# Last expert's down projection split over two PSUM banks and two evacuating engines, with the final normalisation reordered

A Trainium2 kernel in raw Bass, reviewed for correctness before it was run.

## The reference

~~~python
import jax, jax.numpy as jnp
from jax import lax
import numpy as np
D_MODEL = 1024
BATCH = 1
SEQ = 256
DEPTH = 1
GRID_W = 64
NA_HEADS = 8
NA_HEAD_DIM = 64
NA_ROWS = 8
NA_COLS = 16
SWA_Q_HEADS = 8
SWA_KV_HEADS = 2
SWA_HEAD_DIM = 64
SWA_WINDOW = 128
SWA_BLOCK = 128
ROPE_THETA = 10000.0
N_EXPERTS = 32
TOP_K = 4
D_FF_EXPERT = 1024
SWIGLU_LIMIT = 7.0
SWIGLU_ALPHA = 1.702
EXPERT_BLOCK = 256
RMS_EPS = 1e-5
NA_WIDTH = NA_HEADS * NA_HEAD_DIM
SWA_Q_WIDTH = SWA_Q_HEADS * SWA_HEAD_DIM
SWA_KV_WIDTH = SWA_KV_HEADS * SWA_HEAD_DIM
IN_SIZES = (NA_WIDTH, NA_WIDTH, NA_WIDTH, SWA_Q_WIDTH, SWA_KV_WIDTH, SWA_KV_WIDTH, D_MODEL, D_MODEL)
D_IN = sum(IN_SIZES)
IN_SPLITS = tuple(int(v) for v in np.cumsum(IN_SIZES)[:-1])
kernel_name = 'hybrid_natten_swa_moe_encoder'
def rmsnorm(x, g):
    xf = x.astype(jnp.float32)
    y = xf * lax.rsqrt(jnp.mean(xf * xf, axis=-1, keepdims=True) + RMS_EPS)
    return (y * g.astype(jnp.float32)).astype(x.dtype)
def rope(x, pos):
    half = x.shape[-1] // 2
    inv_freq = ROPE_THETA ** (-jnp.arange(half, dtype=jnp.float32) / half)
    ang = pos.astype(jnp.float32)[:, None] * inv_freq[None, :]
    cos = jnp.cos(ang)[None, :, None, :]
    sin = jnp.sin(ang)[None, :, None, :]
    xf = x.astype(jnp.float32)
    x1, x2 = xf[..., :half], xf[..., half:]
    return jnp.concatenate([x1 * cos - x2 * sin, x2 * cos + x1 * sin], axis=-1).astype(x.dtype)
def neighborhood_attention(q, k, v, rpb):
    b, s, h, dh = q.shape
    rows = s // GRID_W
    kr = min(NA_ROWS, rows)
    scale = dh ** -0.5
    qg = q.reshape(b, rows, GRID_W, h, dh)
    kg = k.reshape(b, rows, GRID_W, h, dh)
    vg = v.reshape(b, rows, GRID_W, h, dh)
    col = np.arange(GRID_W)
    cstart = np.clip(col - NA_COLS // 2, 0, GRID_W - NA_COLS)
    cidx = cstart[:, None] + np.arange(NA_COLS)[None, :]
    rpb_c = rpb[:, :, cidx - col[:, None] + NA_COLS - 1]
    def one_row(r):
        rs = jnp.clip(r - kr // 2, 0, rows - kr)
        kw = lax.dynamic_slice_in_dim(kg, rs, kr, axis=1)[:, :, cidx]
        vw = lax.dynamic_slice_in_dim(vg, rs, kr, axis=1)[:, :, cidx]
        qr = lax.dynamic_index_in_dim(qg, r, axis=1, keepdims=False)
        sc = jnp.einsum('bchd,bicjhd->bhcij', qr, kw).astype(jnp.float32) * scale
        dr = rs + jnp.arange(kr) - r + NA_ROWS - 1
        bias = jnp.take(rpb_c, dr, axis=1).transpose(0, 2, 1, 3)
        sc = sc + bias[None].astype(jnp.float32)
        p = jax.nn.softmax(sc.reshape(b, h, GRID_W, kr * NA_COLS), axis=-1)
        p = p.reshape(b, h, GRID_W, kr, NA_COLS).astype(v.dtype)
        return jnp.einsum('bhcij,bicjhd->bchd', p, vw)
    out = lax.map(one_row, jnp.arange(rows))
    return out.transpose(1, 0, 2, 3, 4).reshape(b, s, h * dh)
def sliding_window_gqa(q, k, v, sinks):
    b, s, hq, dh = q.shape
    hkv = k.shape[2]
    grp = hq // hkv
    nb = s // SWA_BLOCK
    scale = dh ** -0.5
    pad = ((0, 0), (SWA_BLOCK, SWA_BLOCK), (0, 0), (0, 0))
    kp = jnp.pad(k, pad).reshape(b, nb + 2, SWA_BLOCK, hkv, dh)
    vp = jnp.pad(v, pad).reshape(b, nb + 2, SWA_BLOCK, hkv, dh)
    kband = jnp.concatenate([kp[:, :-2], kp[:, 1:-1], kp[:, 2:]], axis=2)
    vband = jnp.concatenate([vp[:, :-2], vp[:, 1:-1], vp[:, 2:]], axis=2)
    qb = q.reshape(b, nb, SWA_BLOCK, hkv, grp, dh)
    sc = jnp.einsum('bnqkgd,bnjkd->bkgnqj', qb, kband).astype(jnp.float32) * scale
    qpos = jnp.arange(SWA_BLOCK)[:, None]
    koff = jnp.arange(3 * SWA_BLOCK)[None, :] - SWA_BLOCK
    rel_ok = jnp.abs(koff - qpos) <= SWA_WINDOW
    kabs = jnp.arange(nb)[:, None] * SWA_BLOCK + koff
    in_seq = (kabs >= 0) & (kabs < s)
    mask = rel_ok[None, :, :] & in_seq[:, None, :]
    sc = jnp.where(mask[None, None, None], sc, -jnp.inf)
    sink = sinks.astype(jnp.float32).reshape(1, hkv, grp, 1, 1, 1)
    m = jnp.maximum(jnp.max(sc, axis=-1, keepdims=True), sink)
    e = jnp.exp(sc - m)
    p = (e / (jnp.sum(e, axis=-1, keepdims=True) + jnp.exp(sink - m))).astype(v.dtype)
    o = jnp.einsum('bkgnqj,bnjkd->bnqkgd', p, vband)
    return o.reshape(b, s, hq * dh)
def moe_clamped_swiglu(h, w_router, b_router, w1, b1, w2, b2):
    b, s, d = h.shape
    t = b * s
    xt = h.reshape(t, d)
    logits = (xt @ w_router + b_router).astype(jnp.float32)
    top_v, top_i = lax.top_k(logits, TOP_K)
    gates = jax.nn.softmax(top_v, axis=-1)
    n_assign = t * TOP_K
    e_id = top_i.reshape(n_assign).astype(jnp.int32)
    tok = jnp.arange(n_assign, dtype=jnp.int32) // TOP_K
    wts = gates.reshape(n_assign)
    order = jnp.argsort(e_id, stable=True)
    e_sorted = e_id[order]
    counts = jnp.bincount(e_id, length=N_EXPERTS)
    start = jnp.cumsum(counts) - counts
    padded = (counts + EXPERT_BLOCK - 1) // EXPERT_BLOCK * EXPERT_BLOCK
    pend = jnp.cumsum(padded)
    pstart = pend - padded
    dest = pstart[e_sorted] + jnp.arange(n_assign, dtype=jnp.int32) - start[e_sorted]
    n_rows = n_assign + N_EXPERTS * EXPERT_BLOCK
    n_blk = n_rows // EXPERT_BLOCK
    row_tok = jnp.full((n_rows,), t, jnp.int32).at[dest].set(tok[order])
    row_w = jnp.zeros((n_rows,), jnp.float32).at[dest].set(wts[order])
    blk_exp = jnp.minimum(jnp.searchsorted(pend, jnp.arange(n_blk) * EXPERT_BLOCK, side='right'), N_EXPERTS - 1)
    x_ext = jnp.concatenate([xt, jnp.zeros((1, d), xt.dtype)], axis=0)
    def expert_block(args):
        rows, ex = args
        xb = x_ext[rows]
        gu = xb @ w1[ex] + b1[ex]
        gate = jnp.minimum(gu[:, :D_FF_EXPERT], SWIGLU_LIMIT)
        up = jnp.clip(gu[:, D_FF_EXPERT:], -SWIGLU_LIMIT, SWIGLU_LIMIT)
        glu = gate * jax.nn.sigmoid(gate * SWIGLU_ALPHA)
        return ((up + 1.0) * glu) @ w2[ex] + b2[ex]
    yb = lax.map(expert_block, (row_tok.reshape(n_blk, EXPERT_BLOCK), blk_exp))
    contrib = yb.reshape(n_rows, d).astype(jnp.float32) * row_w[:, None]
    y = jax.ops.segment_sum(contrib, row_tok, num_segments=t + 1)[:t]
    return y.reshape(b, s, d).astype(h.dtype)
def setup_inputs(seed: int = 0) -> dict:
    key = jax.random.key(seed)
    ks = jax.random.split(key, 18)
    f32 = jnp.float32
    def nrm(k, shape, scale):
        return jax.random.normal(k, shape, f32) * scale
    return {
        'x': nrm(ks[0], (BATCH, SEQ, D_MODEL), 1.0),
        'norm1_g': 1.0 + nrm(ks[1], (DEPTH, D_MODEL), 0.02),
        'w_in': nrm(ks[2], (DEPTH, D_MODEL, D_IN), D_MODEL ** -0.5),
        'b_in': nrm(ks[3], (DEPTH, D_IN), 0.02),
        'na_rpb': nrm(ks[4], (DEPTH, NA_HEADS, 2 * NA_ROWS - 1, 2 * NA_COLS - 1), 0.5),
        'swa_sinks': nrm(ks[5], (DEPTH, SWA_Q_HEADS), 1.0),
        'w_up_a': nrm(ks[6], (DEPTH, NA_WIDTH, D_MODEL), NA_WIDTH ** -0.5),
        'w_up_b': nrm(ks[7], (DEPTH, SWA_Q_WIDTH, D_MODEL), SWA_Q_WIDTH ** -0.5),
        'w_out': nrm(ks[8], (DEPTH, D_MODEL, D_MODEL), D_MODEL ** -0.5),
        'norm2_g': 1.0 + nrm(ks[9], (DEPTH, D_MODEL), 0.02),
        'w_router': nrm(ks[10], (DEPTH, D_MODEL, N_EXPERTS), D_MODEL ** -0.5),
        'b_router': nrm(ks[11], (DEPTH, N_EXPERTS), 0.01),
        'w1': nrm(ks[12], (DEPTH, N_EXPERTS, D_MODEL, 2 * D_FF_EXPERT), D_MODEL ** -0.5),
        'b1': nrm(ks[13], (DEPTH, N_EXPERTS, 2 * D_FF_EXPERT), 0.02),
        'w2': nrm(ks[14], (DEPTH, N_EXPERTS, D_FF_EXPERT, D_MODEL), D_FF_EXPERT ** -0.5),
        'b2': nrm(ks[15], (DEPTH, N_EXPERTS, D_MODEL), 0.02),
        'final_g': 1.0 + nrm(ks[16], (D_MODEL,), 0.02),
    }
def reference(x, norm1_g, w_in, b_in, na_rpb, swa_sinks, w_up_a, w_up_b, w_out,
              norm2_g, w_router, b_router, w1, b1, w2, b2, final_g):
    b, s, _ = x.shape
    pos = jnp.arange(s, dtype=jnp.int32)
    for l in range(DEPTH):
        h = rmsnorm(x, norm1_g[l])
        proj = h @ w_in[l] + b_in[l]
        qa, ka, va, qb, kb, vb, ga, gb = jnp.split(proj, IN_SPLITS, axis=-1)
        oa = neighborhood_attention(
            qa.reshape(b, s, NA_HEADS, NA_HEAD_DIM),
            ka.reshape(b, s, NA_HEADS, NA_HEAD_DIM),
            va.reshape(b, s, NA_HEADS, NA_HEAD_DIM),
            na_rpb[l])
        ob = sliding_window_gqa(
            rope(qb.reshape(b, s, SWA_Q_HEADS, SWA_HEAD_DIM), pos),
            rope(kb.reshape(b, s, SWA_KV_HEADS, SWA_HEAD_DIM), pos),
            vb.reshape(b, s, SWA_KV_HEADS, SWA_HEAD_DIM),
            swa_sinks[l])
        merged = jax.nn.sigmoid(ga) * (oa @ w_up_a[l]) + jax.nn.sigmoid(gb) * (ob @ w_up_b[l])
        x = x + merged @ w_out[l]
        h2 = rmsnorm(x, norm2_g[l])
        x = x + moe_clamped_swiglu(h2, w_router[l], b_router[l], w1[l], b1[l], w2[l], b2[l])
    return rmsnorm(x, final_g)
_drawn_inputs = setup_inputs
def setup_inputs(seed=0):
    import zlib
    import numpy as np
    out = dict(_drawn_inputs(seed))
    spreads = {}
    factors = {'swa_sinks': 64.0,
     'b1': 14.988,
     'b2': 17.365,
     'final_g': 23.39,
     'norm1_g': 3.84,
     'norm2_g': 4.646,
     'b_router': 5.13}
    for name, (base, spread) in spreads.items():
        noise = np.random.default_rng([zlib.crc32(name.encode()), seed]).standard_normal(out[name].shape)
        drawn = base * np.exp(spread * noise) if base else spread * noise
        out[name] = __import__('jax').numpy.asarray(drawn.astype(out[name].dtype))
    for name, factor in factors.items():
        out[name] = (out[name] * factor).astype(out[name].dtype)
    return out
~~~

## The kernel before

This version passed the check below.

Parts that the change does not touch are left out, as marked.

~~~python
from contextlib import ExitStack
import numpy as np
import concourse.bass as bass
from concourse import mybir
F32 = mybir.dt.float32
BF16 = mybir.dt.bfloat16
I32 = mybir.dt.int32
ALU = mybir.AluOpType
ACT = mybir.ActivationFunctionType
AX = mybir.AxisListType
P = 128
D = 1024
T = 256
MT = T // P
KD = D // P
GRID_W, ROWS, NA_ROWS, NA_COLS = 64, 4, 8, 16
HEADS, DH = 8, 64
NA_W = HEADS * DH
KV_HEADS = 2
WINDOW = 128
THETA = 10000.0
E, TOPK, FF = 32, 4, 1024
LIMIT, ALPHA, EPS = 7.0, 1.702, 1e-5
D_IN = 3 * NA_W + NA_W + 2 * KV_HEADS * DH + 2 * D
SCALE = DH ** -0.5
CW = 256
SLOT_F = 2048
SLOTS = 12
N_IN = D_IN // CW
N_UP = 4
N_OUT = D // CW
PRE = N_IN + N_UP + N_OUT
PAIR_F = 2 * SLOT_F
PAIRS = 12
W1_CH, W2_CH = D // (2 * P), FF // (4 * P)
EARLY_AT = 7
CAP = 64
PARTS = 3
OVER = 16
OVER_MAX = T * TOPK // (CAP + 1)
NBC = E + OVER
DR = 6
RPB_W = 2 * NA_COLS - 1
RPB = (2 * NA_ROWS - 1) * RPB_W
NEG = -1.0e30
FAR = 4096.0
UNLISTED = -3.0e38
_W_KEPT = [("ident", P), ("before", P), ("slot", P), ("over", OVER), ("expert", 1), ("groups", PARTS * E), ("fold", E)]
_W_ATTN = [("cos", T), ("sin", T), ("na_mask", GRID_W),
           ("swa_mask", MT * T)]
KEPT_W, ATTN_W = (sum(w for _, w in part) for part in (_W_KEPT, _W_ATTN))
CONST = {}
# ... lines 53 to 56 left out
CONST_W = _at
# ... lines 58 to 88 left out
def build_block(nc, consts, vec_in, xT_in, norm1_g, w_in, b_in, na_rpb, swa_sinks, w_up_a, w_up_b, w_out,
                norm2_g, w_router, b_router, w1, b1, w2, b2, final_g, out):
    with ExitStack() as ctx:
        def sb(name, shape, dt=F32):
            return ctx.enter_context(nc.sbuf_tensor(name, shape, dt))
        def sem(name):
            return ctx.enter_context(nc.semaphore(name))
# ... lines 96 to 185 left out
        bank = ctx.enter_context(nc.psum_tensor("bank", [P, 8, 512], F32))
# ... lines 187 to 217 left out
        o_done, o_ready, sig_ready = sem("o_done"), sem("o_ready"), sem("sig_ready")
        merged_ready, out_block_done = sem("merged_ready"), sem("out_block_done")
        x2T_ready, x2_sq_ready, x2_summed = sem("x2T_ready"), sem("x2_sq_ready"), sem("x2_summed")
        x2_turned, x2n_ready, wr_ready, x2_ssq_done = sem("x2_turned"), sem("x2n_ready"), sem("wr_ready"), sem("x2_ssq_done")
        logT_done, logT_ready, log_done = sem("logT_done"), sem("logT_ready"), sem("log_done")
        top_ready, top_exp, chosen_ready, count_done = sem("top_ready"), sem("top_exp"), sem("chosen_ready"), sem("count_done")
        place_ready, extra_ready, start_done = sem("place_ready"), sem("extra_ready"), sem("start_done")
        tr_done, tr_ready, list_done, ctrl_ready = sem("tr_done"), sem("tr_ready"), sem("list_done"), sem("ctrl_ready")
        pick_ready, pick_g_ready, b1_pick_ready = sem("pick_ready"), sem("pick_g_ready"), sem("b1_pick_ready")
        xg_done, xg_ready, xgT_done, xgT_ready = sem("xg_done"), sem("xg_ready"), sem("xgT_done"), sem("xgT_ready")
        gate_done, gate_ready, sigm_ready, hid_ready = sem("gate_done"), sem("gate_ready"), sem("sigm_ready"), sem("hid_ready")
        hidT_done, hidT_ready = sem("hidT_done"), sem("hidT_ready")
        scatT_done, scatT_ready, down_ready, scatter_done = sem("scatT_done"), sem("scatT_ready"), sem("down_ready"), sem("scatter_done")
        piece_landed = [sem(f"last_piece_landed{n}") for n in range(8)]
        z_done, square_act, act_out = sem("z_done"), sem("square_act"), sem("act_out")
        y_done, out_ready, out_stored = sem("y_done"), sem("out_ready"), sem("out_stored")
        def C(name):
            at = CONST[name]
            if at.start < KEPT_W:
                return cst[:, at]
            return attn_cst[:, at.start - KEPT_W:at.stop - KEPT_W]
        def slot_of(chunk):
            return (chunk - 1) % SLOTS if chunk else SLOTS
        def landings(chunk):
            return 16 * ((chunk - 1) // SLOTS + 1) if chunk else 16
        HALVES = slice(0, SLOT_F), slice(SLOT_F, PAIR_F)
        LAST_CUTS = {3: [(0, HALVES[0]), (1, HALVES[1])], 4: [(2, HALVES[0]), (3, HALVES[1])],
                     5: [(4, HALVES[0]), (5, slice(2048, 3072)), (6, slice(3072, 4096))]}
        BEFORE_LAST = 7
        SPLIT = [0, W1_CH]
        def pair_of(par, c):
            return c if par else BLK + c
        BLK = W1_CH + W2_CH
        LISTED = 9
        assert PRE == 2 * SLOTS + 1
        assert 2 * BLK == PAIRS and N_IN * CW == D_IN
        UNITS = HEADS
        GATE_C = 9
        ROPE_C = GATE_C
        SEVEN_C = GATE_C + 2
        UNIT_C = [5, 6, 7, 8, 12, 13, 14, 15]
        TURN_C = [6, 7, 8, 9, 13, 14, 15, 16]
        unit_at = lambda table, c: table.index(c) if c in table else None
        BS, BT, BO, BK = 3, 5, 7, 3
        BF, BQ, BR = 4, 6, 7
        UPB = [4, 2, 0, 6]
        OUTB = [2, 3, 0]
        WARM = 10
        FIRST = [slice(0, 2), slice(2, 4), slice(4, KD)]
        BG, BU, BX, BH = 0, 1, 2, 3
        BY, LOG, LOGN, SSQ, RANK = 4, 1, 2, 0, 2
        def bcast(v, at, n):
            return bass.AP(v.tensor, at, [[0, P], [1, n]])
        def w_block(c, kh, a):
            w = ring[:, slot_of(c), :].rearrange("p (k n) -> p k n", n=CW)
            return w[:, 4 * kh:4 * kh + 4, a * P:(a + 1) * P]
        def h_block(kh, m):
            return hT[:, 4 * kh:4 * kh + 4, m * P:(m + 1) * P]
        def gate_bank(c, part):
            return (2 * (c - SEVEN_C) + part + 2) % 3
        def projected(c, a):
            return half_(BF)[:, 1, :] if (c, a) == (0, 1) else half_(c % 3)[:, a, :]
        block = ctx.enter_context(nc.Block())
        @block.sync
        def _(sp):
            for n, ks in enumerate(FIRST):
                cols = slice(ks.start * CW, ks.stop * CW)
                sp.dma_start(xT[:, ks, :], xT_in[:, ks, :]).then_inc(xT_landed[n], 16)
                sp.dma_start(ring[:, SLOTS, cols], w_in[0][:, cols]).then_inc(first_landed[n] if n < 2 else landed[SLOTS], 16)
            def chunk_source(n):
                if n < N_IN:
# ... lines 289 to 293 left out
                return w_out[n]
            def load_chunk(blk, c, par, used):
                sp.wait_ge(chunk_used, used)
                sp.dma_start(pairs[:, pair_of(par, c), :], pair_source(blk, c)).then_inc(pair_landed[par][c], 16)
            def pair_source(e, c, cols=slice(0, PAIR_F)):
                w, at = (w1, c) if c < W1_CH else (w2, c - W1_CH)
                return w[bass.ds(e, 1), :, at, cols].rearrange("e p n -> p (e n)")
            def load_half(blk, c, par, part, landed):
                cols = slice(part * SLOT_F, (part + 1) * SLOT_F)
                sp.dma_start(pairs[:, pair_of(par, c), cols], pair_source(blk, c, cols)).then_inc(landed, 16)
            for n in range(1, PRE):
                if n == SLOTS + 1:
                    load_chunk(0, 0, 0, 1)
                if n > SLOTS:
                    sp.wait_ge(chunk_used, n - SLOTS + 1)
                sp.dma_start(ring[:, slot_of(n), :], chunk_source(n)).then_inc(landed[slot_of(n)], 16)
                if n == 2:
# ... lines 311 to 333 left out
            load_chunk(1, 4, 1, outp + 2)
            sp.wait_ge(chunk_used, outp + 3)
            load_half(1, 5, 1, 0, half_landed[0])
            sp.wait_ge(chunk_used, PRE)
            load_half(1, 5, 1, 1, pair_landed[1][5])
            load_half(0, 5, 0, 0, pair_landed[0][5])
            for c in range(BLK):
# ... lines 341 to 344 left out
                load_half(2, c, 0, 0, half_landed[2 + SPLIT.index(c)])
                sp.wait_ge(chunk_used, PRE + c + 1)
                load_half(2, c, 0, 1, pair_landed[0][c])
            for c in range(BLK):
# ... lines 349 to 355 left out
            for c in range(BLK):
                if c == W1_CH:
                    sp.wait_ge(chunk_used, (E - 4) * BLK + PRE + BLK)
                    load_half(E - 2, BLK - 1, 0, 0, piece_landed[BEFORE_LAST])
                    load_half(E - 2, BLK - 1, 0, 1, pair_landed[0][BLK - 1])
                if c not in LAST_CUTS:
                    load_chunk(E - 1, c, 1, (E - 3) * BLK + PRE + c + 1)
                    continue
                sp.wait_ge(chunk_used, (E - 3) * BLK + PRE + c + 1)
                for n, cols in LAST_CUTS[c]:
                    sp.dma_start(pairs[:, pair_of(1, c), cols], pair_source(E - 1, c, cols)).then_inc(piece_landed[n], 16)
            sp.wait_ge(chunk_used, PRE + (E - 1) * BLK + 1)
            sp.dma_start(gf_b, bcast(final_g, 0, D)).then_inc(final_g_landed, 16)
            sp.wait_ge(ctrl_ready, 1)
# ... lines 370 to 383 left out
        def _(pool):
# ... lines 385 to 400 left out
            def weight_sums(c):
                n, s = c - SEVEN_C, w_sums[:, c % 2]
                pool.wait_ge(landed[slot_of(c)], landings(c))
                if n >= 2:
                    pool.wait_ge(chunk_used, c - 1)
                pool.tensor_tensor(s[:, 0], w_block(c, 0, 0), w_block(c, 0, 1), ALU.subtract).then_inc(w_sum_ready, 1)
                pool.wait_ge(w_sum_ready, 4 * n + 1)
# ... lines 408 to 419 left out
        def _(pe):
# ... lines 421 to 424 left out
            def project_first():
                w = ring[:, SLOTS, :].rearrange("p (k n) -> p k n", n=CW)
                for n, ks in enumerate(FIRST):
                    pe.wait_ge(first_landed[n] if n < 2 else landed[SLOTS], 16)
                    for a in range(2):
                        for k in range(ks.start, ks.stop):
                            if a == 0:
                                pe.wait_ge(xg1_ready, k + 1)
                            last = pe.matmul(projected(0, a), w[:, k, a * P:(a + 1) * P], xg1[:, k, :],
                                             start=k == 0, stop=k == KD - 1)
                last.then_inc(chunk_used, 1)
            def sum_squares():
                pe.wait_ge(ones_set, 1)
# ... lines 438 to 441 left out
            def spread_scale():
# ... lines 443 to 445 left out
                last.then_inc(scale_done, 1)
            def product(dst, a, b):
                for k in range(4):
                    last = pe.matmul(dst, a[:, k, :], b[:, k, :], start=k == 0, stop=k == 3)
                return last
            def gate_products(c, part):
# ... lines 452 to 460 left out
                if part == 0:
                    pe.wait_ge(landed[slot_of(c)], landings(c))
                    product(dst[:, 0, :], w_block(c, 0, 0), h_block(0, 0))
                    pe.wait_ge(w_sum_ready, 4 * n + 1)
# ... lines 465 to 469 left out
                    pe.wait_ge(w_sum_ready, 4 * n + 3)
                    product(dst[:, 3, :], s[:, 1], h_sums[:, 1]).then_inc(gate_half_done, 1)
                else:
                    product(dst[:, 0, :], w_block(c, 1, 0), h_block(1, 0))
                    product(dst[:, 1, :], w_block(c, 1, 1), h_sums[:, 3])
                    pe.wait_ge(w_sum_ready, 4 * n + 4)
                    product(dst[:, 2, :], s[:, 2], h_block(1, 1)).then_inc(chunk_used, 1)
            def project(c, turned):
                if c >= 3:
                    pe.wait_ge(proj_read_dve, c - 2)
                w = ring[:, slot_of(c), :].rearrange("p (k n) -> p k n", n=CW)
                pe.wait_ge(landed[slot_of(c)], landings(c))
                dst = half_(c % 3)
                src = xg1 if c == 1 else hT
# ... lines 484 to 563 left out
            for n in range(N_UP):
# ... lines 565 to 573 left out
                w = ring[:, slot_of(c), :].rearrange("p (k n) -> p k n", n=512)
                pe.wait_ge(landed[slot_of(c)], landings(c))
                for j in range(4):
                    for k in range(4):
                        last = pe.matmul(half_(UPB[n] + j // 2)[:, j % 2, :], w[:, k, j * P:(j + 1) * P],
                                         oT[:, 4 * branch + k, :], start=k == 0, stop=k == 3)
                last.then_inc(chunk_used, 1)
            def out_block(b, ks):
                c = N_IN + N_UP + b // 2
                w = ring[:, slot_of(c), :].rearrange("p (k n) -> p k n", n=CW)
                if ks[0] == 0:
                    pe.wait_ge(landed[slot_of(c)], landings(c))
                    if b >= 3:
                        pe.wait_ge(x2T_ready, b - 2)
                for k in ks:
                    if b < 3 and k in (0, 4):
                        pe.wait_ge(merged_ready, 2 if b == 2 else k // 4 + 1)
                    last = pe.matmul(half_(OUTB[b % 3])[:, 0, :], w[:, k, b % 2 * P:(b % 2 + 1) * P], merged[:, k, :],
                                     start=k == 0, stop=k == KD - 1)
                if ks[-1] == KD - 1:
                    last.then_inc(chunk_used if b % 2 else out_block_done, 1)
            def turn_x2(b):
                pe.wait_ge(x2T_ready, b + 1)
# ... lines 597 to 640 left out
            parts = [(BG, 0), (BG, 1), (BU, 0), (BU, 1)]
            def add_b1(b, first=False):
                pe.wait_ge(b1_pick_ready, b + 1)
                if not first:
# ... lines 645 to 679 left out
            def list_blocks(step):
                if step == 0:
                    pe.wait_ge(extra_ready, 1)
                    pe.wait_ge(down_ready, LISTED)
                    pe.matmul(bank[0:E, BH, 0:1], C("before")[0:E, 0:E], extra[:, 0:1],
                              start=True, stop=True).then_inc(start_done, 1)
# ... lines 686 to 691 left out
                if step == 2:
# ... lines 693 to 700 left out
                    pe.matmul(bank[0:1, BH, 5 * OVER:5 * OVER + 1], extra[:, 0:1], ones[0:E, 0:1],
                              start=True, stop=True).then_inc(list_done, 1)
            def scatter(closes=False):
                for m in range(MT):
                    for a in range(2):
# ... lines 706 to 708 left out
                    if closes:
                        last.then_inc(y_done, 1)
                if not closes:
                    last.then_inc(scatter_done, 1)
            LIST_K = [2, 4, 6]
            TURN_F = 4
            def outer_product(b, par, landings, first=False, last_one=False, scatter_at=None, listed=False):
                if not first:
                    add_b1(b)
                for k in range(D // P):
# ... lines 719 to 724 left out
                    elif k % 2 == 0:
                        pe.wait_ge(pair_landed[par][k // 2], landings)
                    at = k % 2 * SLOT_F
                    kT = xgT[:, (k % 4) * P + k // 4 * CAP:(k % 4) * P + (k // 4 + 1) * CAP]
# ... lines 729 to 734 left out
                    if k % 2:
                        last.then_inc(chunk_used, 1)
                    if first and k == 0:
                        last.then_inc(half_used, 1)
                    if listed and k in LIST_K:
                        list_blocks(LIST_K.index(k))
                        if k == LIST_K[-1]:
                            add_b2()
            def turn_hidden(b, to):
                pe.wait_ge(hid_ready, b + 1)
                turn(to, lambda j: hid[:, j * P:(j + 1) * P], 4, hidT_done)
# ... lines 746 to 748 left out
            def scatter_previous(b):
                pe.wait_ge(down_ready, b)
                scatter()
            def gather_next(b, tiles=range(MT)):
                pe.wait_ge(pick_ready, b + 2)
                gather(tiles)
            def turn_next(b):
                pe.wait_ge(xg_ready, b + 2)
                turn_gathered()
            def expert_block(b, par, landings, first=False, listed=False):
                outer_product(b, par, landings, first, listed=listed)
                if first:
                    gather_next(b)
                else:
                    scatter_previous(b)
                    gather_next(b, [0])
                turn_hidden(b, BH)
                turn_picked(b)
                if not first:
                    gather_next(b, [1])
                pe.wait_ge(hidT_ready, b + 1)
                inner_product(b, par, landings, range(0, 4), first=first)
                turn_next(b)
                inner_product(b, par, landings, range(4, 8), first=first)
            def inner_product(b, par, landings, fs, hidT=hidT, first=False, landed_at={}, to=BH):
                for f in fs:
                    c = W1_CH + f // 4
                    if f in landed_at:
                        pe.wait_ge(piece_landed[landed_at[f]], 16)
                    elif f % 4 == 0:
                        pe.wait_ge(pair_landed[par][c], landings)
                    at = f % 4 * D
                    fT = hidT[:, (f % 4) * P + f // 4 * CAP:(f % 4) * P + (f // 4 + 1) * CAP]
                    for a in range(2):
                        last = pe.matmul(bank[CAP * a:CAP * (a + 1), to, :], fT,
                                         pairs[:, pair_of(par, c), at + a * 512:at + (a + 1) * 512],
                                         start=f == 0, stop=f == FF // P - 1)
                    if f % 4 == 3:
                        last.then_inc(chunk_used, 1)
                    if first and f == 1:
                        last.then_inc(half_used, 1)
            pe.sem_inc(scatT_done, 1)
            pe.sem_inc(scatter_done, 1)
            pe.wait_ge(pick_ready, 1)
            pe.wait_ge(x2n_ready, MT)
            gather()
            pe.wait_ge(xg_ready, 1)
            turn_gathered()
            pe.wait_ge(half_landed[1], 16)
            expert_block(0, 0, 16, first=True)
            pe.wait_ge(half_landed[0], 16)
# ... lines 800 to 810 left out
            gather_next(b, [0])
            turn_hidden(b, BH)
            turn_picked(b)
            gather_next(b, [1])
            pe.wait_ge(hidT_ready, b + 1)
            inner_product(b, 0, full, range(0, 4))
            turn_next(b)
            outer_product(b + 1, 1, full, last_one=True)
            inner_product(b, 0, full, range(4, 6), landed_at={4: BEFORE_LAST})
            turn_hidden(b + 1, BG)
            pe.wait_ge(pair_landed[0][BLK - 1], full)
            inner_product(b, 0, full, range(6, 8))
            turn_picked(b + 1)
            pe.wait_ge(hidT_ready, b + 2)
            pieces = {0: 2, 2: 3, 4: 4, 6: 5, 7: 6}
            inner_product(b + 1, 1, full, range(0, 2), xgT, landed_at=pieces, to=BG)
            scatter_previous(b + 1)
            inner_product(b + 1, 1, full, range(2, 8), xgT, landed_at=pieces, to=BG)
            n_over = pe.value_load(ctrl[0:1, OVER:OVER + 1], min_val=0, max_val=OVER_MAX)
            with pe.If(n_over > 0):
                pe.wait_ge(down_ready, E)
                gather_next(E - 1)
                turn_next(E - 1)
                with pe.Fori(0, OVER_MAX) as j:
                    with pe.If(j < n_over):
                        expert_block(j + E, 0, j * 16 + 16 * (E // 2 + 1))
                    pe.nop()
                pe.nop()
            pe.wait_ge(down_ready, n_over + E)
            pe.wait_ge(scatT_ready, n_over + (E + 1))
            scatter(closes=True)
        @block.vector
        def _(dve):
            ch = Chain(dve, dve_step)
            def norm1():
                dve.wait_ge(vec_landed, 16)
                for n, ks in enumerate(FIRST):
                    dve.wait_ge(xT_landed[n], 16)
                    for k in range(ks.start, ks.stop):
                        g1 = vec[:, D_IN // P + k:D_IN // P + k + 1]
                        dve.tensor_scalar(xg1[:, k, :], xT[:, k, :], g1, None, ALU.mult).then_inc(xg1_ready, 1)
                dve.wait_ge(square_done, 3)
                dve.tensor_reduce(sq_sum, square[:].rearrange("p k t -> p t k"), AX.X, ALU.add).then_inc(sq_sum_ready, 1)
                dve.wait_ge(ssq_done, 1)
                dve.tensor_scalar(msq[:, 0, :], bank[:, BQ, 0:MT], 1.0 / D, EPS, ALU.mult, ALU.add).then_inc(msq_ready, 1)
# ... lines 856 to 867 left out
            def read_projection(c):
                dve.wait_ge(chunk_used, c + 1)
                src = half_(c % 3)
                if c in (4, 5):
# ... lines 872 to 913 left out
            def mix_second(c):
                dve.wait_ge(chunk_used, c + 1)
                m2, m4, m3 = (quarter(gate_bank(c, 1))[:, q, :] for q in range(3))
                dve.scalar_tensor_tensor(out=gate_of(c, 0, 0), in0=m2, scalar=vec[:, 2 * c:2 * c + 1], in1=mixed[:, 0],
# ... lines 918 to 1005 left out
            def make_b1_pick(col):
                dve.tensor_copy(b1_pick[:], is_exp[:, col].to_broadcast([PARTS * E, CAP])).then_inc(b1_pick_ready, 1)
            for part in range(PARTS):
                rows = slice(part * E, (part + 1) * E)
# ... lines 1010 to 1015 left out
            for hf in range(2):
                dve.wait_ge(sig_ready, hf + 1)
                ga, gb = gates[:, 4 * hf:4 * hf + 4, :], gates[:, KD + 4 * hf:KD + 4 * hf + 4, :]
                lifted = lambda b: bank[:, b:b + 2, :].rearrange("p b (a t) -> p (b a) t", t=T)
                dve.wait_ge(chunk_used, N_IN + 2 * hf + 1)
                dve.tensor_tensor(ga, ga, lifted(UPB[2 * hf]), ALU.mult)
                dve.wait_ge(chunk_used, N_IN + 2 * hf + 2)
                ch.link(dve.tensor_tensor(gb, gb, lifted(UPB[2 * hf + 1]), ALU.mult))
                dve.tensor_tensor(ga, ga, gb, ALU.add).then_inc(merged_ready, 1)
# ... lines 1025 to 1029 left out
            for b in range(KD):
                if b % 2:
                    dve.wait_ge(chunk_used, N_IN + N_UP + b // 2 + 1)
                else:
                    dve.wait_ge(out_block_done, b // 2 + 1)
# ... lines 1035 to 1072 left out
            def scale_gathered(b):
                dve.wait_ge(xgT_done, b + 1)
                g2 = vec[:, D_IN // P + KD:D_IN // P + 2 * KD].rearrange("p (a j) -> p j a", a=2)
                for a in range(2):
                    cols = lambda v: v.rearrange("p (j a s) -> p j a s", j=4, a=2)[:, :, a, :]
                    dve.tensor_tensor(cols(xgT), cols(bank[:, BX, :]),
                                      g2[:, :, a:a + 1].to_broadcast([P, 4, CAP]), ALU.mult).then_inc(xgT_ready, 1)
            dve.memset(place[:, :, E:NBC], -1.0)
            dve.wait_ge(top_exp, 1)
# ... lines 1082 to 1094 left out
            def list_blocks():
# ... lines 1096 to 1104 left out
                dve.tensor_tensor(sel_off[:], from_j[:], over[:], ALU.mult).then_inc(tr_ready, 1)
                dve.wait_ge(tr_done, 1)
                dve.tensor_copy(shareT, bank[:, BH, 0:T])
                dve.tensor_copy(placeT, bank[0:E, BH, T:2 * T]).then_inc(tr_ready, 1)
                dve.wait_ge(list_done, 1)
                lists = bank[:, BH, 0:4 * OVER].rearrange("p (a m j) -> p a m j", a=2, m=MT)
                dve.tensor_copy(place[:, :, E:NBC], lists[:, 0])
                dve.tensor_copy(share[:, :, E:NBC], lists[:, 1])
                dve.tensor_copy(is_exp[:, E:NBC], bank[0:PARTS * E, BH, 6 * OVER:7 * OVER])
                dve.tensor_copy(ctrl[:], bank[0:1, BH, 4 * OVER:5 * OVER + 1]).then_inc(ctrl_ready, 1)
                dve.wait_ge(ctrl_ready, 1)
            count_blocks()
            scale_gathered(0)
            chain = [ch.n]
            STEPS = 2
            def down(b, used, source=BH):
                dve.wait_ge(chunk_used, used)
                dve.wait_ge(scatter_done, b + 1)
                dve.tensor_copy(down_s, bank[:, source, :]).then_inc(down_ready, 1)
            def expert_block(b, listed=False, place_in_order=None):
                one, nxt = bass.ds(b, 1), bass.ds(b + 1, 1)
                outer_used = b * BLK + PRE + W1_CH
                hT_bank, hT_to = BH, hidT
                if place_in_order == 1:
                    outer_used, hT_bank, hT_to = outer_used - 1, BG, xgT
                dve.wait_ge(scatT_done, b + 1)
                for m in range(MT):
                    last = dve.tensor_scalar(pick_g[:, m, :], C("slot"), place[:, m, one], share[:, m, one],
                                             ALU.is_equal, ALU.mult)
                last.then_inc(pick_g_ready, 1)
                dve.wait_ge(xg_done, b + 1)
                make_pick(nxt)
                if listed:
                    ch.base, ch.n = b * STEPS + chain[0], 0
# ... lines 1139 to 1141 left out
                dve.wait_ge(gate_done, b + 1)
                dve.tensor_scalar(gate_s, bank[:, BG, :], LIMIT, None, ALU.min).then_inc(gate_ready, 1)
                dve.wait_ge(chunk_used, outer_used)
                ch.link(dve.tensor_scalar(bank[:, BU, :], bank[:, BU, :], LIMIT, -LIMIT, ALU.min, ALU.max))
                dve.wait_ge(gate_ready, b + 1)
                ch.link(dve.scalar_tensor_tensor(out=bank[:, BU, :], in0=bank[:, BU, :], scalar=1.0, in1=gate_s,
                                                 op0=ALU.add, op1=ALU.mult))
                dve.wait_ge(sigm_ready, b + 1)
                dve.tensor_tensor(hid, bank[:, BU, :], sig_s, ALU.mult).then_inc(hid_ready, 1)
                make_b1_pick(nxt)
                dve.wait_ge(hidT_done, b + 1)
                dve.tensor_copy(hT_to, bank[:, hT_bank, :]).then_inc(hidT_ready, 1)
                if place_in_order == 1:
                    down(b - 1, b * BLK + PRE + W1_CH)
                else:
                    scale_gathered(b + 1)
                if place_in_order != 0:
                    down(b, b * BLK + PRE + BLK, BG if place_in_order == 1 else BH)
                assert ch.n == STEPS
            with dve.Fori(0, LISTED) as b:
                expert_block(b)
            expert_block(LISTED, listed=True)
            with dve.Fori(LISTED + 1, E - 2) as b:
                expert_block(b)
            expert_block(E - 2, place_in_order=0)
            expert_block(E - 1, place_in_order=1)
            n_over = dve.value_load(ctrl[0:1, OVER:OVER + 1], min_val=0, max_val=OVER_MAX)
            with dve.If(n_over > 0):
                scale_gathered(E)
                with dve.Fori(0, OVER_MAX) as j:
                    with dve.If(j < n_over):
                        expert_block(j + E)
                    dve.nop()
                dve.nop()
            dve.wait_ge(final_g_landed, 16)
            def weigh(m, a):
                return dve.tensor_tensor(x2n[:, m, a * 512:(a + 1) * 512], bank[:, BY + 2 * m + a, :],
                                         gf_b[:, a * 512:(a + 1) * 512], ALU.mult)
            def mean_square(m):
                dve.wait_ge(square_act, 2 * m + 2)
                dve.tensor_scalar(msq[:, 2, m:m + 1], ssq[:, 0, m:m + 1], ssq[:, 1, m:m + 1], EPS,
                                  ALU.add, ALU.add).then_inc(msq_ready, 1)
            def scale_out(m):
                dve.wait_ge(rstd_ready, 3 + m)
                dve.wait_ge(z_done, 2 * m + 2)
                dve.tensor_scalar(x2n[:, m, 0:512], x2n[:, m, 0:512], rstd[:, 2, m:m + 1], None,
                                  ALU.mult).then_inc(out_ready, 1)
            for m in range(MT):
                dve.wait_ge(y_done, m + 1)
                weigh(m, 1).then_inc(z_done, 1)
                dve.wait_ge(square_act, 2 * m + 1)
                weigh(m, 0).then_inc(z_done, 1)
                if m == 0:
                    mean_square(0)
            scale_out(0)
            mean_square(1)
            scale_out(1)
        @block.scalar
        def _(act):
            act.dma_start(vec[:], vec_in).then_inc(vec_landed, 16)
            act.dma_start(C("ident"), consts[:, CONST["ident"]]).then_inc(ident_landed, 16)
            for n, ks in enumerate(FIRST):
                act.wait_ge(xT_landed[n], 16)
                act.activation(square[:, ks, :], xT[:, ks, :], ACT.Square).then_inc(square_done, 1)
            act.dma_start(v_bias[:, 0:NA_W], bcast(b_in, 2 * NA_W, NA_W)).then_inc(attn_small_landed, 16)
            act.dma_start(v_bias[:, NA_W:], bcast(b_in, 4 * NA_W + P, P)).then_inc(attn_small_landed, 16)
            act.dma_start(sink_b[:], bcast(swa_sinks, 0, HEADS)).then_inc(attn_small_landed, 16)
            act.wait_ge(vec_landed, 16)
            def exponentials(u):
                s = prob[u % 2]
                act.wait_ge(max_ready, u + 1)
                if u > 4:
# ... lines 1214 to 1221 left out
            def read_probs(u):
# ... lines 1223 to 1225 left out
                act.activation(probT[:].rearrange("p i k t -> p (i k t)"),
                               bank[:, BT:BT + 2, :].rearrange("p b n -> p (b n)"), ACT.Identity).then_inc(probT_ready, 1)
            def scale_probs(u):
                s = prob[u % 2]
# ... lines 1230 to 1240 left out
            def copy_keys():
                act.wait_ge(k_turned, 1)
                for g in range(KV_HEADS):
                    act.activation(kbT[DH * (1 - g):DH * (2 - g), g, :], kraw[DH * g:DH * g + DH, :],
                                   ACT.Identity).then_inc(k_shifted, 1)
            def read_gates(c):
                act.wait_ge(chunk_used, c + 1)
                for a in range(2):
                    b = 2 * (c - GATE_C) + a
                    last = act.activation(gates[:, b, :], half_(c % 3)[:, a, :], ACT.Identity, bias=vec[:, 2 * c + a:2 * c + a + 1])
                last.then_inc(proj_read_act, 1)
            for c in range(N_IN):
# ... lines 1253 to 1259 left out
                if turned is not None and c > GATE_C:
                    act.wait_ge(o_done, turned + 1)
                    act.activation(oT[:, turned, :], bank[:, BO, 0:T], ACT.Identity).then_inc(o_ready, 1)
                if c == GATE_C - 1:
                    shift_blocks(qbT[:, 0:2, :], shifted[:, 0:2, :], 7)
# ... lines 1265 to 1292 left out
            last.then_inc(top_exp, 1)
            def copy_gathered(b, first=False):
                act.wait_ge(xg_done, b + 1)
                if not first:
                    act.wait_ge(hid_ready, b)
                act.activation(xg, bank[:, BX, :], ACT.Identity).then_inc(xg_ready, 1)
            act.sem_inc(scatT_ready, 1)
            copy_gathered(0, first=True)
            def expert_block(b, last_one=False):
                act.wait_ge(gate_ready, b + 1)
                act.activation(sig_s, gate_s, ACT.Sigmoid, scale=ALPHA).then_inc(sigm_ready, 1)
                if not last_one:
                    copy_gathered(b + 1)
                act.wait_ge(scatT_done, b + 2)
                act.wait_ge(scatter_done, b + 1)
                act.activation(scatT, bank[:, BU, 0:T], ACT.Identity).then_inc(scatT_ready, 1)
            expert_block(0)
            with act.Fori(1, E - 1) as b:
                expert_block(b)
            expert_block(E - 1, last_one=True)
            act.wait_ge(ctrl_ready, 1)
            n_over = act.value_load(ctrl[0:1, OVER:OVER + 1], min_val=0, max_val=OVER_MAX)
            with act.If(n_over > 0):
                copy_gathered(E)
                with act.Fori(0, OVER_MAX) as j:
                    with act.If(j < n_over):
                        expert_block(j + E)
                    act.nop()
                act.nop()
            for m in range(MT):
                act.wait_ge(y_done, m + 1)
                for a in range(2):
                    if a:
                        act.wait_ge(z_done, 2 * m + 1)
                    act.activation(junk[:, 2 * m + a, :], bank[:, BY + 2 * m + a, :], ACT.Square, scale=D ** -0.5,
                                   accum_out=ssq[:, a, m:m + 1]).then_inc(square_act, 1)
            for m in range(MT):
                act.wait_ge(rstd_ready, 3 + m)
                act.activation(x2n[:, m, 512:D], x2n[:, m, 512:D], ACT.Identity, scale=rstd[:, 2, m:m + 1]).then_inc(act_out, 1)
                act.wait_ge(act_out, m + 1)
                act.dma_start(out[0, m * P:(m + 1) * P, 512:D], x2n[:, m, 512:D]).then_inc(out_stored, 16)
_INS = ["x", "norm1_g", "w_in", "b_in", "na_rpb", "swa_sinks", "w_up_a", "w_up_b", "w_out", "norm2_g",
        "w_router", "b_router", "w1", "b1", "w2", "b2", "final_g"]
def tiles_of(inputs):
    def rows_and_columns(w, n, width):
        return w.reshape(-1, P, n, width).transpose(2, 1, 0, 3).reshape(n, P, SLOT_F)
    def row_groups(w, n):
        return w.reshape(E, n, -1, P, w.shape[-1]).transpose(0, 3, 1, 2, 4).reshape(E, P, n, PAIR_F)
    def bias_rows(rpb):
# ... lines 1342 to 1358 left out
def kernel(**inputs):
# ... lines 1360 to 1364 left out
    for name, a in [("consts", shape_constants())] + [(n, np.ascontiguousarray(tiled[n] if n in tiled else inputs[n]))
                                                           for n in ["vec", "xT"] + _INS[1:]]:
        arrays[f"in_{name}"] = a
        args.append(nc.dram_tensor(f"in_{name}", a.shape, mybir.dt.from_np(a.dtype), kind="ExternalInput").ap())
    out = nc.dram_tensor("out_0", (1, T, D), F32, kind="ExternalOutput").ap()
# ... lines 1370 to 1373 left out
~~~

## The change

The tail of the kernel is shortened by letting the vector and scalar engines share the evacuation of the last expert's down projection. The tensor engine writes each 512-column half as two 256-column pieces into banks `BG` and `BX`; the vector engine copies one piece into `down_s` while the scalar engine copies the other, and a new semaphore `last_down_act` reports the second copy. The closing RMSNorm is also reordered. Both upper halves are weighed as soon as they are complete, the mean squares are issued early, and the lower halves are weighed while the inverse root is being computed.

~~~diff
--- before.py
+++ after.py
@@ -1,4 +1,5 @@
+import itertools
 from contextlib import ExitStack
 import numpy as np
 import concourse.bass as bass
 from concourse import mybir
@@ -229,8 +230,10 @@
         hidT_done, hidT_ready = sem("hidT_done"), sem("hidT_ready")
         scatT_done, scatT_ready, down_ready, scatter_done = sem("scatT_done"), sem("scatT_ready"), sem("down_ready"), sem("scatter_done")
         piece_landed = [sem(f"last_piece_landed{n}") for n in range(8)]
         z_done, square_act, act_out = sem("z_done"), sem("square_act"), sem("act_out")
+        weighed = sem("weighed")
+        last_down_act = sem("last_down_act")
         y_done, out_ready, out_stored = sem("y_done"), sem("out_ready"), sem("out_stored")
         def C(name):
             at = CONST[name]
             if at.start < KEPT_W:
@@ -264,8 +267,9 @@
         OUTB = [2, 3, 0]
         WARM = 10
         FIRST = [slice(0, 2), slice(2, 4), slice(4, KD)]
         BG, BU, BX, BH = 0, 1, 2, 3
+        LAST_DOWN = BG, BX
         BY, LOG, LOGN, SSQ, RANK = 4, 1, 2, 0, 2
         def bcast(v, at, n):
             return bass.AP(v.tensor, at, [[0, P], [1, n]])
         def w_block(c, kh, a):
@@ -769,20 +773,21 @@
                 pe.wait_ge(hidT_ready, b + 1)
                 inner_product(b, par, landings, range(0, 4), first=first)
                 turn_next(b)
                 inner_product(b, par, landings, range(4, 8), first=first)
-            def inner_product(b, par, landings, fs, hidT=hidT, first=False, landed_at={}, to=BH):
+            def inner_product(b, par, landings, fs, hidT=hidT, first=False, landed_at={}, to=(BH,)):
                 for f in fs:
                     c = W1_CH + f // 4
                     if f in landed_at:
                         pe.wait_ge(piece_landed[landed_at[f]], 16)
                     elif f % 4 == 0:
                         pe.wait_ge(pair_landed[par][c], landings)
                     at = f % 4 * D
                     fT = hidT[:, (f % 4) * P + f // 4 * CAP:(f % 4) * P + (f // 4 + 1) * CAP]
-                    for a in range(2):
-                        last = pe.matmul(bank[CAP * a:CAP * (a + 1), to, :], fT,
-                                         pairs[:, pair_of(par, c), at + a * 512:at + (a + 1) * 512],
+                    width = 512 // len(to)
+                    for a, (n, bk) in itertools.product(range(2), enumerate(to)):
+                        cols = slice(at + a * 512 + n * width, at + a * 512 + (n + 1) * width)
+                        last = pe.matmul(bank[CAP * a:CAP * (a + 1), bk, 0:width], fT, pairs[:, pair_of(par, c), cols],
                                          start=f == 0, stop=f == FF // P - 1)
                     if f % 4 == 3:
                         last.then_inc(chunk_used, 1)
                     if first and f == 1:
@@ -822,22 +827,24 @@
             inner_product(b, 0, full, range(6, 8))
             turn_picked(b + 1)
             pe.wait_ge(hidT_ready, b + 2)
             pieces = {0: 2, 2: 3, 4: 4, 6: 5, 7: 6}
-            inner_product(b + 1, 1, full, range(0, 2), xgT, landed_at=pieces, to=BG)
+            inner_product(b + 1, 1, full, range(0, 2), xgT, landed_at=pieces, to=LAST_DOWN)
             scatter_previous(b + 1)
-            inner_product(b + 1, 1, full, range(2, 8), xgT, landed_at=pieces, to=BG)
+            inner_product(b + 1, 1, full, range(2, 8), xgT, landed_at=pieces, to=LAST_DOWN)
             n_over = pe.value_load(ctrl[0:1, OVER:OVER + 1], min_val=0, max_val=OVER_MAX)
             with pe.If(n_over > 0):
                 pe.wait_ge(down_ready, E)
+                pe.wait_ge(last_down_act, 1)
                 gather_next(E - 1)
                 turn_next(E - 1)
                 with pe.Fori(0, OVER_MAX) as j:
                     with pe.If(j < n_over):
                         expert_block(j + E, 0, j * 16 + 16 * (E // 2 + 1))
                     pe.nop()
                 pe.nop()
             pe.wait_ge(down_ready, n_over + E)
+            pe.wait_ge(last_down_act, 1)
             pe.wait_ge(scatT_ready, n_over + (E + 1))
             scatter(closes=True)
         @block.vector
         def _(dve):
@@ -1116,12 +1123,12 @@
             count_blocks()
             scale_gathered(0)
             chain = [ch.n]
             STEPS = 2
-            def down(b, used, source=BH):
+            def down(b, used, source=BH, width=512):
                 dve.wait_ge(chunk_used, used)
                 dve.wait_ge(scatter_done, b + 1)
-                dve.tensor_copy(down_s, bank[:, source, :]).then_inc(down_ready, 1)
+                dve.tensor_copy(down_s[:, 0:width], bank[:, source, 0:width]).then_inc(down_ready, 1)
             def expert_block(b, listed=False, place_in_order=None):
                 one, nxt = bass.ds(b, 1), bass.ds(b + 1, 1)
                 outer_used = b * BLK + PRE + W1_CH
                 hT_bank, hT_to = BH, hidT
@@ -1154,10 +1161,12 @@
                 if place_in_order == 1:
                     down(b - 1, b * BLK + PRE + W1_CH)
                 else:
                     scale_gathered(b + 1)
-                if place_in_order != 0:
-                    down(b, b * BLK + PRE + BLK, BG if place_in_order == 1 else BH)
+                if place_in_order == 1:
+                    down(b, b * BLK + PRE + BLK, LAST_DOWN[0], 256)
+                elif place_in_order is None:
+                    down(b, b * BLK + PRE + BLK)
                 assert ch.n == STEPS
             with dve.Fori(0, LISTED) as b:
                 expert_block(b)
             expert_block(LISTED, listed=True)
@@ -1182,20 +1191,21 @@
                 dve.tensor_scalar(msq[:, 2, m:m + 1], ssq[:, 0, m:m + 1], ssq[:, 1, m:m + 1], EPS,
                                   ALU.add, ALU.add).then_inc(msq_ready, 1)
             def scale_out(m):
                 dve.wait_ge(rstd_ready, 3 + m)
-                dve.wait_ge(z_done, 2 * m + 2)
                 dve.tensor_scalar(x2n[:, m, 0:512], x2n[:, m, 0:512], rstd[:, 2, m:m + 1], None,
                                   ALU.mult).then_inc(out_ready, 1)
-            for m in range(MT):
-                dve.wait_ge(y_done, m + 1)
-                weigh(m, 1).then_inc(z_done, 1)
-                dve.wait_ge(square_act, 2 * m + 1)
-                weigh(m, 0).then_inc(z_done, 1)
-                if m == 0:
-                    mean_square(0)
+            dve.wait_ge(y_done, 1)
+            weigh(0, 1).then_inc(z_done, 1)
+            dve.wait_ge(y_done, 2)
+            weigh(1, 1).then_inc(z_done, 1)
+            mean_square(0)
+            weigh(0, 0).then_inc(weighed, 1)
+            dve.wait_ge(weighed, 1)
             scale_out(0)
             mean_square(1)
+            weigh(1, 0).then_inc(weighed, 1)
+            dve.wait_ge(weighed, 2)
             scale_out(1)
         @block.scalar
         def _(act):
             act.dma_start(vec[:], vec_in).then_inc(vec_landed, 16)
@@ -1309,8 +1319,11 @@
             expert_block(0)
             with act.Fori(1, E - 1) as b:
                 expert_block(b)
             expert_block(E - 1, last_one=True)
+            act.wait_ge(chunk_used, E * BLK + PRE)
+            act.wait_ge(scatter_done, E)
+            act.activation(down_s[:, 256:512], bank[:, LAST_DOWN[1], 0:256], ACT.Identity).then_inc(last_down_act, 1)
             act.wait_ge(ctrl_ready, 1)
             n_over = act.value_load(ctrl[0:1, OVER:OVER + 1], min_val=0, max_val=OVER_MAX)
             with act.If(n_over > 0):
                 copy_gathered(E)
@@ -1322,9 +1335,9 @@
             for m in range(MT):
                 act.wait_ge(y_done, m + 1)
                 for a in range(2):
                     if a:
-                        act.wait_ge(z_done, 2 * m + 1)
+                        act.wait_ge(z_done, m + 1)
                     act.activation(junk[:, 2 * m + a, :], bank[:, BY + 2 * m + a, :], ACT.Square, scale=D ** -0.5,
                                    accum_out=ssq[:, a, m:m + 1]).then_inc(square_act, 1)
             for m in range(MT):
                 act.wait_ge(rstd_ready, 3 + m)
~~~

## The check

The check is the build for the chip, then a run in the instruction-level simulator with its race detector on. The run must end, and the outputs must be finite and agree with the reference within bounds. The ways it can end:

A. it passes
B. a data race: two accesses to the same memory (SBUF, PSUM or DRAM) that nothing orders, a PSUM bank conflict among them
C. a semaphore race: a wait that different increments can meet, or an increment or clear that is not ordered with a wait and can change what the wait sees
D. deadlock or hang: instructions wait on each other for ever, whether the build finds the cycle, the simulator stops, or the run times out
E. NaN or inf turns up in an output or on the way
F. wrong values: finite, but they differ from the reference by more than the check allows
G. a read of memory that was never written or still holds another tile's data, or an access out of bounds
H. the build refuses the kernel: no space, an operand or instruction that the hardware rules do not allow, or a check of the builder such as low-precision accumulation
I. the chip stops the program with an error

## The review, before the run

**Bank `BX` as a second target (highest risk).** The earlier users of `BX` are the gather and its transpose.
- The scalar engine's `copy_gathered(31)` reads the gather. The tensor engine waits for that read in `turn_next(30)` through `pe.wait_ge(xg_ready, b + 2)`.
- `scale_gathered(31)` reads the transpose. That read finishes before expert 31's hidden transpose is copied and `hidT_ready` reaches 32, and the tensor engine waits for this before `inner_product(b + 1, 1, full, range(0, 2), xgT, ..., to=LAST_DOWN)`.

So `BX` is free. `BG` is free after the same `hidT_ready` wait, because that copy was its last read. `turn_picked` uses `BU`, and `scatter` uses banks 4 to 7.

**Layout.** `itertools.product(range(2), enumerate(to))` unpacks as `a, (n, bk)`.
- With two banks the width is 256, and the columns are `a*512 + n*256`. Bank `BG` holds `down_s[:, 0:256]` and `BX` holds `down_s[:, 256:512]` on all 128 partitions, which matches the two copies.
- With the default `(BH,)` the width is 512 and the columns are the old ones.
- `start=f == 0` opens one group per bank and partition half. The two groups in one bank lie on partitions 0-63 and 64-127, which are different quadrants, so neither clears the other.
- Columns 256-511 of both banks keep old data that nobody reads.

**Counts at the hand-over.**
- `BLK` is 6 and `PRE` is 25. The total of `chunk_used` after expert 31 is 25 + 192 = 217, which equals `E * BLK + PRE`. The last increment rides on the final `BX` matmul, after every `BG` matmul.
- `scatter_done` starts at 1 and gains 31 from `scatter_previous(1..31)`, so it reaches `E` = 32 only when expert 30's scatter has read `down_s`.
- That scatter waited for `down(30)`. The scalar engine's write is therefore ordered after both the old write and the old read.
- The two new copies write disjoint columns and read different banks.

**Readers of `down_s`.** The closing scatter waits for `down_ready` at `n_over + E` and for `last_down_act`. In the overflow branch, `pe.wait_ge(last_down_act, 1)` comes before `gather_next(E - 1)` rewrites `BX`. It also comes before the first overflow scatter. The later `down(E)` waits for `scatter_done` 33, which the tensor engine raises only after that wait, so it cannot collide with the scalar engine's write. No `chunk_used` increment can run ahead while the scalar engine waits, because the tensor engine is held by `last_down_act`. There is no cycle: the scalar engine needs only increments already issued by the tensor engine.

**`down` calls.** Expert 30 (`place_in_order=0`) still makes none. Expert 31 makes `down(30)` at full width from `BH`, then its own at width 256. All others are unchanged, so `down_ready` still totals 32 before overflow.

**Final normalisation.** `z_done` now counts only `weigh(0,1)` and `weigh(1,1)`, so the scalar engine's `z_done, m + 1` is the right threshold for banks 5 and 7.
- `weigh(0,0)` reads bank 4 after `mean_square(0)` has waited for `square_act` 2, so the scalar engine's read of bank 4 is over.
- `weigh(1,0)` reads bank 6 after `square_act` 4.
- While the vector engine reads bank 4, the scalar engine can only be on 6 or 7; while the vector engine reads 7, the scalar engine is on 4, 5 or 6.
- The tensor engine's writes to banks 6 and 7 are closed by `y_done` 2.

**Read after write on `x2n`.** The lower halves use `weighed` 1 and 2 before each `scale_out`, replacing the removed `z_done, 2 * m + 2`. The scalar engine's in-place scaling of the upper halves follows its own `z_done` waits of 1 and 2. `scale_out(0)` preceded `mean_square(1)` in the old order as well, so whatever produces `rstd_ready` cannot stall on the new one.

**Numerics, space and rules.** Products and order over `f` are unchanged. Copy dtypes are the same. Two extra semaphores should still fit. PSUM outputs stay within one bank.

**Least trust.** The omitted lines: another wait on `z_done` above 2 would hang, and an unexpected view behind `down_s` could matter. The visible users of `z_done` were all updated, and `down_s` already receives a `[128, 512]` copy.

Chances: A 0.90, B 0.04, C 0.01, D 0.02, E 0.005, F 0.01, G 0.005, H 0.01, I 0.00.

Forecast: A

## The result

The version passed the check. It also gave the right result on a Trainium2 chip.

## Which parts matter

Each of these was run through the same check:

- the change without its part at lines 832 to 840 (from `gather_next(E - 1)`) of the kernel before: failed with a data race ("RaceCondition: Single-core race (core 0) / READ(work) without proper synchronization with prior op WRITE(work) which is Activation instruction #203, but this READ is only synchronized with Activation instructions through #202. / Prior Instruction I-3245 : ACT Activation wait:S[scatter_done]>=32 out=[dt.float32@work_set+2816:[[3200, 128], [1, 256]]] in=[dt.float32@bank_set+1024:[[4096, 128], [1, 256]], 0, 1, 0] func=ActivationFunctionType.Identity  update:S[last_down_act]++1")
- the change without its part at lines 1186 to 1326 (from `dve.wait_ge(z_done, 2 * m + 2)`) of the kernel before: deadlocked ("DeadlockException: Deadlock detected! / simulate(): machine quiescent with 21 timeline(s) still parked — deadlock: /   core 0 I-2269: parked on SemWait { wait: SyncWait { sync_type: semaphore, id: 234, ant_name: Some("last_down_act"), wait_mode: sem_ge_imm, wait_value: Some(1), wait_reg: None }, receive_overhead_ns: 12 }")

## Why

**The second copy of `down_s`.** The closing scatter reads `down_s`, and half of it is now written by the scalar engine. The vector engine's `down_ready` covers only columns 0 to 255. `pe.wait_ge(last_down_act, 1)` orders the other half.

A run decides this. With both added tensor-engine waits left out, the detector reported a READ(work) unordered with an activation that writes 256 columns at `work_set+2816`, reads `bank_set+1024` (bank 2, which is `BX`) and updates `last_down_act`. The read was ordered only through Activation #202, and the copy is #203. That fits `scatT_ready`, whose last increment in `expert_block(E - 1, last_one=True)` comes just before the new copy in the scalar engine's code. So the old waits stop one activation short.

**The increment behind that wait.** In code order the tensor engine waits for `last_down_act` in the overflow branch and again before `scatter(closes=True)`. The only increment is on the scalar engine, after `expert_block(E - 1, last_one=True)` and before its `y_done` waits. The run without the part at lines 1186 to 1326 removed that increment and kept the waits; it deadlocked with an instruction parked on `last_down_act` at 1. The closing scatter is what raises `y_done`, so the vector and scalar tails cannot proceed either. In the full change the scalar engine needs only `chunk_used` and `scatter_done` counts that the tensor engine issues before its first `last_down_act` wait, so there is no cycle.

**When the scalar copy may start.** `act.wait_ge(chunk_used, E * BLK + PRE)` is 32·6 + 25 = 217, the same value as `down(31)`: 31·6 + 25 + 6. The last increment sits on the final matmul into `BX`, after all those into `BG`. `act.wait_ge(scatter_done, E)` holds the write back until expert 30's scatter has read `down_s`; the race message prints that wait as `wait:S[scatter_done]>=32`. That scatter is also issued before the matmul that raises `chunk_used` to 217, so the first wait reaches past it too by the tensor engine's program order; the copy without the `scatter_done` wait was not run.

**PSUM.** `BG` was last read by the copy that raises `hidT_ready` to 32, and `BX` by `scale_gathered(31)` before it. The tensor engine waits for that count before the split product. The two groups in each bank lie in partitions 0-63 and 64-127, in different quadrants, so neither `start` clears the other. The scatter between `f` 1 and `f` 2 writes other banks. Each engine then evacuates its own bank.

**Final normalisation.** `z_done` now reaches only 2, so the scalar engine's threshold had to drop from `2 * m + 1` to `m + 1`; the old form would wait for 3 at `m` = 1 and hang (not run). `weighed` replaces the removed `z_done, 2 * m + 2` and orders each lower `weigh` before its `scale_out`. `weigh(0, 0)` reads bank 4 only after `square_act` 2, and `weigh(1, 0)` reads bank 6 only after `square_act` 4, so the two engines stay on different banks.

**Not settled.** The two added tensor-engine waits were removed together, so neither is shown necessary alone, and the race text does not say which scatter was caught. No output prints `n_over`. The race points to 0 in that run, since the overflow branch's `turn_next(E - 1)` would have waited for `copy_gathered(E)`, an activation after #203; so the overflow branch has probably not been exercised. The reordered tail was removed only together with the scalar copy, so its own waits rest on the counts above and on the full run. No timing is shown.

## On a chip

Overlap between the vector and scalar engines on PSUM matters on silicon: the Trainium skill's PSUM page says that two engines on one bank and quadrant at once raise a hardware error and can corrupt data, even when both only read. The check counts an unordered PSUM bank conflict as a race and reported none, and the version also gave the right result on a Trainium2 chip; nothing shown says whether that run entered the overflow branch.

## The review in hindsight

The forecast was right. The deciding step was to treat the scalar engine's copy as a new writer of `down_s` and to look for a wait at every reader: "The closing scatter waits for `down_ready` at `n_over + E` and for `last_down_act`." The run without those waits raced on exactly that buffer, against exactly that activation.

The step that closed the deadlock suspicion also held: "the scalar engine needs only increments already issued by the tensor engine." Removing the increment while keeping the waits gave the hang.

The recount of `z_done` with its new total of 2, and the bank-by-bank pairing of the two engines in the tail, were worked from the printed lines and agree with the pass. The review placed least trust in the omitted lines, where another `z_done` wait above 2 would have hung; the pass shows there was no such trouble. No real flaw stands out.

## What to carry to other kernels

When one copy is split over two engines, list every reader of the destination and check that each waits for both writers; a semaphore from an earlier instruction of the new engine does not cover the new one, as the race here shows. Check also that each new wait has an increment, since the run without the producer deadlocked, and that the increment needs nothing that the waiter issues after that wait. When a semaphore is raised fewer times than before, recompute every threshold that waits on it.
